# A change to a kernel

A Trainium2 kernel in Tile. Each change is traced through the code before it is run; then its result is given, and at the end why.

## The inputs

From the reference program:

~~~python
D_MODEL = 1024
BATCH = 1
SEQ = 512
DEPTH = 1
DEC_BATCH = 8
DEC_SEQ = 1
PAST_LEN = 256
PAGE_SIZE = 128
HEAD_DIM = 64
DN_HEADS = 8
NSA_HEADS = 8
NSA_KV_HEADS = 2
NSA_GROUP = NSA_HEADS // NSA_KV_HEADS
DN_WIDTH = DN_HEADS * HEAD_DIM
NSA_WIDTH = NSA_HEADS * HEAD_DIM
MIX_WIDTH = DN_WIDTH + NSA_WIDTH
CONV_WIDTH = 4
DN_CONV_DIM = 3 * DN_WIDTH
DN_CHUNK = 64
CMP_BLOCK = 64
SEL_BLOCK = 64
TOP_N = 16
N_LOCAL_BLOCKS = 2
WINDOW = 512
CMP_HIDDEN = 128
Q_BLOCK = 128
NSA_KV_KINDS = 6
MEM_LEN = 256
MEM_HEADS = 4
MEM_HEAD_DIM = D_MODEL // MEM_HEADS
D_FF = 4 * D_MODEL
RMS_EPS = 1e-6
FORCE_SCORE = 1e3
NEG_INF = -1e30
ATTN_SCALE = HEAD_DIM ** -0.5
OFF_DN_QKV = 0
OFF_DN_Z = OFF_DN_QKV + DN_CONV_DIM
OFF_DN_B = OFF_DN_Z + DN_WIDTH
OFF_DN_A = OFF_DN_B + DN_HEADS
OFF_NSA_Q = OFF_DN_A + DN_HEADS
OFF_NSA_KV = OFF_NSA_Q + NSA_WIDTH
OFF_NSA_G = OFF_NSA_KV + NSA_KV_KINDS * NSA_KV_HEADS * HEAD_DIM
IN_COLS = OFF_NSA_G + 3 * NSA_HEADS
~~~

The reference program's inputs, by name, type and shape:

~~~text
x_prompt: float32 [1, 512, 1024]
x_sample: float32 [8, 1, 1024]
mem_prompt: float32 [1, 256, 1024]
cache_nsa_kv: float32 [1, 20, 128, 4, 2, 64]
cache_win_kv: float32 [1, 8, 256, 2, 2, 64]
cache_mem_kv: float32 [1, 8, 256, 2, 4, 256]
state_dn_conv: float32 [1, 8, 3, 1536]
state_dn_rec: float32 [1, 8, 8, 64, 64]
page_table: int32 [8, 2]
ln_mix: float32 [1, 1024]
w_in: float32 [1, 1024, 3368]
dn_conv_w: float32 [1, 4, 1536]
dn_a_log: float32 [1, 8]
dn_dt_bias: float32 [1, 8]
dn_norm: float32 [1, 64]
cmp_pe: float32 [1, 2, 64, 64]
cmp_w1: float32 [1, 2, 4096, 128]
cmp_b1: float32 [1, 2, 128]
cmp_w2: float32 [1, 2, 128, 64]
w_out: float32 [1, 1024, 1024]
ln_mem: float32 [1, 1024]
ln_memkv: float32 [1, 1024]
w_mem_q: float32 [1, 1024, 1024]
w_mem_kv: float32 [1, 1024, 2048]
w_mem_o: float32 [1, 1024, 1024]
ln_ffn: float32 [1, 1024]
w_up: float32 [1, 1024, 4096]
w_down: float32 [1, 4096, 1024]
ln_final: float32 [1024]
~~~

## The kernel

This version passes the check below. Parts that the changes do not touch are left out, as marked.

~~~python
from contextlib import ExitStack
import numpy as np
import concourse.bass as bass
from concourse import mybir
F32 = mybir.dt.float32
F32R = mybir.dt.float32r
BF16 = mybir.dt.bfloat16
I32 = mybir.dt.int32
AF = mybir.ActivationFunctionType
ALU = mybir.AluOpType
AX = mybir.AxisListType
TILE = dict(schedule_with_timeline_sim=True)
# ... lines 13 to 21 left out
def constants():
    c = np.zeros((128, C_COLS), np.float32)
    p = np.arange(128)[:, None]
    f = np.arange(128)[None, :]
# ... lines 26 to 29 left out
    c[:, C_CAU:C_CAU + 128] = np.where(f <= p, 0.0, NEG)
    c[:, C_I64:C_I64 + 64] = p % 64 == f[:, :64]
    q = p + 128 * np.arange(4)[None, :]
    ok = (64 * (np.arange(8) + 1) - 1)[None, None, :] <= q[:, :, None]
    c[:, C_CMPM:C_CMPM + 32] = ok.reshape(128, 32)
    c[:, C_CMPA:C_CMPA + 32] = np.where(ok, 0.0, NEG).reshape(128, 32)
    c[:64, C_HB:C_HB + 8] = p[:64] // 8 == np.arange(8)[None, :]
    c[:64, C_XB:C_XB + 8] = np.where(p[:64] // 8 == np.arange(8)[None, :], 0.0, NEG)
    c[:64, C_XC:C_XC + 32] = np.where(p[:64] // 8 == np.arange(32)[None, :] // 4, 0.0, NEG)
    c[:, C_PP] = np.arange(128)
# ... lines 40 to 47 left out
def win_columns():
    q0, k0, v0, z0, kv0 = 0, 512, 1024, 1536, 2576
    tiles = []
    for nm, base in (("k", k0), ("q", q0), ("v", v0)):
        tiles += [(f"{nm}{j}", dims(base + 128 * j)) for j in range(4)]
    tiles += [("ck", dims(kv0)), ("cv", dims(kv0 + 128)), ("sk", dims(kv0 + 256)), ("wk", dims(kv0 + 512)), ("sv", dims(kv0 + 384)), ("wv", dims(kv0 + 640))]
    for r in range(4):
        tiles.append((f"nq{r}", dims(2064 + 64 * r, 64) + dims(2064 + 64 * (r + 4), 64)))
    tiles += [(f"z{j}", dims(z0 + 128 * j)) for j in range(4)]
    return tiles
# ... lines 58 to 64 left out
def layout(i):
    a = {k: np.asarray(v) for k, v in i.items()}
    def fm(x):
        return x.T.reshape(8, 128, -1).transpose(1, 0, 2)
    def panels(w):
        k, n = w.shape
        return w.reshape(k // 1024, 8, 128, n // 128, 128).transpose(0, 3, 2, 1, 4)
    o = {"consts": constants()}
    xp, xs = a["x_prompt"][0], a["x_sample"][:, 0]
    o["xa"] = fm(xp[:256])
    o["xb"] = fm(np.concatenate([xp[256:], xs], 0))
    o["xm"] = fm(a["mem_prompt"][0])
    w = a["w_in"][0]
    o["w_in"] = np.stack([panels(w[:, c])[0, 0] for _, c in win_columns()])
    o["w_bag"] = w[:, bag_columns()].reshape(8, 128, 40).transpose(1, 0, 2)
    wo = a["w_out"][0]
    rows = list(range(512))
    for h in nsa_heads():
        rows += dims(512 + 64 * h, 64)
    o["w_out"] = panels(wo[rows])[0]
    o["w_mq"] = panels(a["w_mem_q"][0])[0]
    o["w_mo"] = panels(a["w_mem_o"][0])[0]
    o["w_mk"] = panels(a["w_mem_kv"][0][:, :1024])[0]
    o["w_mv"] = a["w_mem_kv"][0][:, 1024:].reshape(4, 2, 128, 2, 512).transpose(3, 0, 2, 1, 4)
    o["w_up"] = panels(a["w_up"][0])[0]
    o["w_dn"] = panels(a["w_down"][0])
# ... lines 91 to 94 left out
    al = np.tile(a["dn_a_log"][0][None, :], (128, 4))
    dt = np.tile(a["dn_dt_bias"][0][None, :], (128, 4))
    o["small"] = np.concatenate(
        g + [a["cmp_b1"][0].T, np.concatenate([dnn, dnn])[:, None], cw, cs, al, dt], 1)
# ... lines 99 to 102 left out
    npg = pages.shape[0]
# ... lines 104 to 106 left out
    o["pages"] = np.concatenate([cmp_, skt, sv], 1)
    o["page_table"] = np.tile(a["page_table"].reshape(1, 16), (128, 1))
    win = a["cache_win_kv"][0]
    o["wkt"] = win[:, :, 0].transpose(2, 3, 0, 1).reshape(128, 8, 256)
    o["wv"] = win[:, :, 1].reshape(8, 2, 128, 128).transpose(2, 0, 1, 3)
# ... lines 112 to 116 left out
    return {k: np.ascontiguousarray(v) for k, v in o.items()}
# ... lines 118 to 122 left out
def unlayout(r):
    y = np.concatenate([r["ya"], r["yb"]], 2).transpose(2, 1, 0).reshape(520, 1024)
    kv = r["kvp"].reshape(6, 2, 64, 520).transpose(3, 0, 1, 2)
    win_s = np.concatenate([r["win_s"].reshape(8, 255, 2, 2, 64), kv[512:, 4:][:, None]], 1)[None]
# ... lines 127 to 131 left out
    out = (
        y[:512].reshape(1, 512, 1024), y[512:].reshape(8, 1, 1024),
        kv[:512, :4].reshape(1, 1, 512, 4, 2, 64), kv[:512, 4:].reshape(1, 1, 512, 2, 2, 64),
        np.concatenate([mk, mv], 1).reshape(1, 1, 256, 2, 4, 256),
        cv[:3].reshape(1, 1, 3, 1536), rp,
        kv[512:, :4].reshape(1, 8, 1, 4, 2, 64), win_s,
        np.concatenate([cs, cv[3:].reshape(8, 1, 1536)], 1).reshape(1, 8, 3, 1536),
        r["rec_s"].transpose(2, 1, 0, 3).reshape(1, 8, 8, 64, 64),
    )
    return tuple(np.ascontiguousarray(x) for x in out)
class Build:
    def __init__(self, tc, I, O, dbg=None):
        self.tc, self.nc, self.I, self.O, self.dbg = tc, tc.nc, I, O, dbg
# ... lines 145 to 148 left out
    def mm(self, out, lhsT, rhs, start=True, stop=True):
        self.nc.tensor.matmul(out, lhsT, rhs, start=start, stop=stop, skip_group_check=True)
    def copy(self, out, in_):
        self.flip ^= 1
        if self.flip:
            self.nc.scalar.copy(out, in_)
        else:
            self.nc.vector.tensor_copy(out, in_)
    def transpose(self, out, in_):
        k = in_.shape[0]
        self.nc.tensor.transpose(out, in_, self.ident[:k, :k])
    def psum(self, tag):
        t = self.ps.tile([128, 512], F32, tag=tag, name=f"ps_{tag}", bufs=1 if tag in "om" else 2)
        return t
    def split(self, hi, lo, x):
        self.nc.scalar.copy(hi, x)
        self.nc.vector.tensor_tensor(lo, x, hi.bitcast(F32), op=ALU.subtract)
    def panel(self, src):
# ... lines 167 to 174 stand in the diff
    def mm3(self, out, ahi, alo, bhi, blo, start, stop):
        self.mm(out, ahi, bhi, start=start, stop=False)
        self.mm(out, ahi, blo, start=False, stop=False)
        self.mm(out, alo, bhi, start=False, stop=stop)
    def gemm(self, w, x, n, k0=8):
        hi, lo = w
        ps = self.psum("g")
        m = hi.shape[2]
# ... lines 183 to 189 stand in the diff
        ws = [(j, self.panel(panels[j])) for j in js]
        for h in range(2):
            for j, w in ws:
                done(j, h, self.gemm(w, xs[h], HN[h]))
    def ssq(self, acc, c, x, n, eng=None):
        nc = self.nc
        eng = eng or nc.gpsimd
        if c == 0:
            nc.scalar.activation(acc[:, :n], x, AF.Square)
# ... lines 199 to 201 left out
        eng.tensor_tensor(acc[:, :n], acc[:, :n], sq[:, :n], op=ALU.add)
    def rstd(self, acc, n, tag="t"):
        nc = self.nc
        ps = self.psum(tag)
        self.mm(ps[:, :n], self.ones[:], acc[:, :n])
# ... lines 207 to 210 left out
    def normed(self, x, n, r, gain, hi, lo):
        nc = self.nc
        for c in range(8):
            y = self.tp.tile([128, 264], F32, tag="xn", name="xn", bufs=3)
# ... lines 215 to 217 left out
            self.split(hi[:, c, :], lo[:, c, :], y[:, :n])
# ... lines 219 to 222 left out
    def run(self):
        tc, nc, I = self.tc, self.nc, self.I
        with ExitStack() as es:
            pool = lambda **k: es.enter_context(tc.tile_pool(**k))
            self.cp = pool(name="cp", bufs=1)
            self.xp = pool(name="xp", bufs=1)
            self.xnp = pool(name="xnp", bufs=1)
            self.wp = pool(name="wp", bufs=3)
            self.tp = pool(name="tp", bufs=2)
            self.ps = pool(name="ps", bufs=2, space=bass.MemoryType.PSUM)
            self.dp = pool(name="dp", bufs=1, space=bass.MemoryType.DRAM)
            self.setup()
            self.mixers()
            self.rest()
    def setup(self):
        nc, I, cp = self.nc, self.I, self.cp
# ... lines 239 to 241 left out
        for c in range(0, 8, 2):
            nc.sync.dma_start(self.xh[0][:, c:c + 2, :], I["xa"][:, c:c + 2, :])
        small = self.small = cp.tile([128, S_COLS], F32, name="small")
        nc.sync.dma_start(small[:], I["small"])
        for c in range(0, 8, 4):
            nc.sync.dma_start(self.xh[1][:, c:c + 4, :], I["xb"][:, c:c + 4, :])
        cst = self.cst = cp.tile([128, C_COLS], F32, name="cst")
        nc.sync.dma_start(cst[:], I["consts"])
# ... lines 250 to 259 left out
        self.xn = []
        for h in range(2):
            n = HN[h]
            acc = self.tp.tile([128, 264], F32, tag="ssq", name="ssq")
            for c in range(8):
                self.ssq(acc, c, self.xh[h][:, c, :], n, nc.vector)
            r = self.rstd(acc, n)
            hl = self.xhl(h)
            self.normed(self.xh[h], n, r, 0, *hl)
            self.xn.append(hl)
    def mixers(self):
        tc, nc, I, O = self.tc, self.nc, self.I, self.O
        with ExitStack() as es:
# ... lines 273 to 276 left out
            tiles = win_columns()
            names = [n for n, _ in tiles]
            panels = [I["w_in"][j] for j in range(len(tiles))]
            self.alloc_dn()
            self.zs = self.mp.tile([128, 4, 8], F32, name="zs")
            self.nq = self.mp.tile([128, 4, 520], F32, name="nq")
            self.nk = {b: self.mp.tile([128, 520], F32, name=f"nk{b}") for b in ("s", "w")}
            self.nv = {b: self.mp.tile([128, 4, 128], F32, name=f"nv{b}") for b in ("s", "w")}
            self.vnew = {b: self.mp.tile([8, 128], F32, name=f"vn{b}") for b in ("s", "w")}
            def done(j, h, ps):
                n = names[j]
                if n == "bag":
                    self.bag(h, ps)
                elif n in ("ck", "cv"):
                    self.cmp_tile("ck cv".split().index(n), h, ps)
                elif n[0] in "kqv" and n[1].isdigit():
                    self.dn_tile(n[0], int(n[1]), h, ps)
                elif n[0] == "z":
                    self.z_tile(int(n[1]), h, ps)
                elif n[:2] == "nq":
                    r = int(n[2])
                    t0 = 256 * h
                    nc.scalar.activation(self.nq[:, r, t0:t0 + HN[h]], ps, AF.Copy, scale=0.125)
                else:
# ... lines 301 to 309 stand in the diff
            self.cmp_hidden(0)
            self.cmp_blocks(1)
            run("q0", "q1")
            run("q2", "q3")
            self.dn_mats()
            self.dn_solve()
            self.cmp_hidden(1)
            run("v0", "v1")
            run("v2", "v3")
            run("sk", "wk")
            run("sv", "wv")
            self.dn_samples()
            run("nq0", "nq1")
# ... lines 323 to 336 stand in the diff
        pg = mp.tile([128, 16], I32, name="pg")
        nc.sync.dma_start(pg[:], I["page_table"])
        self.idx = mp.tile([128, 16], I32, name="idx")
        nc.vector.tensor_scalar(self.idx[:], pg[:], 128.0, self.cst[:, C_PP:C_PP + 1], op0=ALU.mult, op1=ALU.add)
        self.w2 = mp.tile([128, 2, 64], F32, name="w2")
        nc.sync.dma_start(self.w2[:], I["w2"])
    def gather(self, out, k, off):
        self.nc.gpsimd.indirect_dma_start(
            out=out, out_offset=None, in_=self.I["pages"],
            in_offset=bass.IndirectOffsetOnAxis(ap=self.idx[:, k:k + 1], axis=0), element_offset=off)
    def cmp_tile(self, kind, h, ps):
        t0 = 256 * h
        if h == 0:
            self.kvt = getattr(self, "kvt", {})
            self.kvt[kind] = self.ap.tile([128, 520], F32, tag="kv", name="kv")
        self.copy(self.kvt[kind][:, t0:t0 + HN[h]], ps)
# ... lines 353 to 356 left out
    def cmp_blocks(self, kind):
        nc = self.nc
        kv = self.kvt[kind]
        G = self.G = self.xp.tile([128, 81, 32], F32, tag="x", name="G")
        src = kv[:, 0:512].rearrange("p (b k r) -> p b k r", b=8, r=2)
        for g in range(2):
            for par in range(2):
                self.copy(G[64 * par:64 * par + 64, 8 * g:8 * g + 8, :], src[64 * g:64 * g + 64, :, :, par])
        nc.gpsimd.dma_start(G[:, 16, :], self.I["pe"][kind])
        for k in range(16):
            self.gather(G[:, 17 + 4 * k:21 + 4 * k, :].rearrange("p a b -> p (a b)"), k, 128 * kind)
    def cmp_hidden(self, kind):
        nc, mp, ap, G = self.nc, self.mp, self.ap, self.G
        ps1 = self.psum("m")
        for q in range(4):
            w = self.wp.tile([128, 8, 128], F32, tag="raw", name="w1", bufs=2)
            nc.sync.dma_start(w[:], self.I["w1"][kind, q])
# ... lines 374 to 382 left out
        if kind == 0:
# ... lines 384 to 388 left out
            for g in range(2):
                p = slice(64 * g, 64 * g + 64)
# ... lines 391 to 405 left out
    def kv_tile(self, n, h, ps):
        nc, ap = self.nc, self.ap
        t0 = 256 * h
        br = n[0]
        kind = {"sk": 2, "sv": 3, "wk": 4, "wv": 5}[n]
        if n[1] == "k":
            dst = self.nk[br]
        else:
            if h == 0:
                self.kvt[kind] = ap.tile([128, 520], F32, tag="kv", name="kv")
            dst = self.kvt[kind]
        self.copy(dst[:, t0:t0 + HN[h]], ps)
# ... lines 418 to 420 left out
        if n[1] == "v":
# ... lines 422 to 424 left out
            self.copy(self.nv[br][:].rearrange("p c f -> p (c f)"), pt[:])
            pt = self.psum("t")
            self.transpose(pt[0:8, 0:128], dst[:, 512:520])
            self.copy(self.vnew[br][:], pt[0:8, 0:128])
# ... lines 429 to 434 left out
    def decay(self, out, x, dt, al, shape):
        nc = self.nc
        y = self.mp.tile(shape, F32, name=f"dy{shape[0]}")
        l = self.mp.tile(shape, F32, name=f"dl{shape[0]}")
# ... lines 439 to 441 left out
        nc.scalar.activation(l[:], l[:], AF.Ln, bias=self.eps[:shape[0], 1:2])
# ... lines 443 to 445 left out
    def bag(self, h, ps):
        nc, mp, sm = self.nc, self.mp, self.small
        if h == 0:
            self.bt = self.ap.tile([128, 520], F32, tag="pre", name="bt", bufs=3)[0:40]
        bt = self.bt
        self.copy(bt[:, 256 * h:256 * h + HN[h]], ps)
# ... lines 452 to 477 left out
        self.be = mp.tile([128, 2, 32], F32, name="be")
# ... lines 479 to 488 left out
    def alloc_dn(self):
        mp = self.mp
        self.qk = [mp.tile([128, 2, 2, 512], F32, tag=f"qk{i}", name=f"qk{i}") for i in range(2)]
        self.vt = mp.tile([128, 4, 512], F32, name="vt")
        self.kt = mp.tile([128, 4, 512], F32, name="kt")
        self.P = mp.tile([128, 4, 8, 128], F32, name="P")
# ... lines 495 to 500 left out
    def dn_tile(self, kind, j, h, ps):
        nc, ap, sm = self.nc, self.ap, self.small
        ct = {"q": 0, "k": 4, "v": 8}[kind] + j
        if h == 0:
            self.pre = getattr(self, "pre", {})
            pre = self.pre[ct] = ap.tile([128, 515], F32, tag="pre", name="pre", bufs=3)
            nc.gpsimd.memset(pre[:, 0:3], 0.0)
            nc.scalar.copy(pre[:, 3:259], ps)
            return
        pre = self.pre.pop(ct)
        nc.scalar.copy(pre[:, 259:515], ps[:, 0:256])
        nc.scalar.copy(self.cv[:, ct, 3:11], ps[:, 256:264])
        nc.gpsimd.tensor_copy(self.cv[:, ct, 0:3], pre[:, 512:515])
        acc = ap.tile([128, 512], F32, tag="acc", name="acc")
        w = lambda i: sm[:, S_CW + 4 * ct + i:S_CW + 4 * ct + i + 1]
        nc.scalar.activation(acc[:], pre[:, 0:512], AF.Copy, scale=w(0))
        for i in range(1, 4):
            nc.vector.scalar_tensor_tensor(acc[:], pre[:, i:i + 512], w(i), acc[:], op0=ALU.mult, op1=ALU.add)
        s = ap.tile([128, 512], F32, tag="sgm", name="sgm")
        nc.vector.tensor_scalar(s[:], acc[:], -43.0, None, op0=ALU.max)
        self.silu_gate(s[:], None)
        nc.gpsimd.tensor_tensor(acc[:], acc[:], s[:], op=ALU.mult)
        if kind == "v":
            src = acc[:]
        else:
            nc.scalar.activation(s[:], acc[:], AF.Square)
# ... lines 527 to 530 left out
            src = []
            for i in range(2):
                dst = self.qk[i][:, :, "qk".index(kind), 128 * j:128 * j + 128]
                src += [dst[:, 0], dst[:, 1]]
                c2 = lambda x: x[:, 256 * i:256 * i + 256].rearrange("p (c t) -> p c t", c=2)
                nc.vector.scalar_tensor_tensor(dst, c2(acc), 0.125 if kind == "q" else 1.0, c2(s), op0=ALU.mult, op1=ALU.mult)
# ... lines 537 to 539 left out
        for c in range(4):
            self.transpose(pt[:, 128 * c:128 * c + 128], src[c] if kind == "k" else src[:, 128 * c:128 * c + 128])
        pt = pt[:].rearrange("p (c f) -> p c f", c=4)
        if kind == "v":
            self.copy(self.vt[:, :, 128 * j:128 * j + 128], pt)
        else:
            sc = self.ex[:, 1, :, 2 * j:2 * j + 2].unsqueeze(3).to_broadcast([128, 4, 2, 64])
            nc.vector.tensor_tensor(self.kt[:, :, 128 * j:128 * j + 128].rearrange("p c (e d) -> p c e d", e=2),
                                    pt.rearrange("p c (e d) -> p c e d", e=2), sc, op=ALU.mult)
    def dn_decay(self):
        nc, ap, tri = self.nc, self.ap, self.cst[:, C_TRI:C_TRI + 128]
        t4 = tri.unsqueeze(1).to_broadcast([128, 4, 128])
        for c in range(4):
            for g in range(2):
                G = ap.tile([128, 4, 128], F32, tag="DT", name="GT")
# ... lines 555 to 557 left out
                dt = self.P[:, c, 4 * g:4 * g + 4, :]
                nc.scalar.activation(dt.rearrange("p h i -> p (h i)"), E[:], AF.Exp)
                nc.gpsimd.tensor_tensor(dt, dt, t4, op=ALU.mult)
    def dn_mats(self):
        nc, ap, P = self.nc, self.ap, self.P
        self.aqd = self.dp.tile([4, 128, 8, 128], F32, name="aqd")
        for c in range(4):
            AQ = ap.tile([128, 8, 128], F32, tag=("nb", "Xs")[c % 2], name="AQ", bufs=1)
            qT, kT = (self.qk[c // 2][:, c % 2, i, :] for i in range(2))
            for g in range(2):
                for e in range(2):
                    r = slice(64 * e, 64 * e + 64)
                    pk = self.psum("s")
                    for a in range(2):
                        t = slice(128 * (2 * g + a), 128 * (2 * g + a) + 128)
                        self.mm(pk[:, 128 * a:128 * a + 128], kT[r, t], kT[r, t])
                        self.mm(pk[:, 256 + 128 * a:384 + 128 * a], kT[r, t], qT[r, t])
                    hs = slice(4 * g + e, 4 * g + 4, 2)
                    nc.vector.tensor_tensor(AQ[:, hs, :], pk[:, 256:512].rearrange("p (a i) -> p a i", a=2), P[:, c, hs, :], op=ALU.mult)
                    for a in range(2):
                        h = 4 * g + 2 * a + e
                        nc.vector.scalar_tensor_tensor(P[:, c, h, :], pk[:, 128 * a:128 * a + 128], self.sg[:, c, h:h + 1],
                                                       P[:, c, h, :], op0=ALU.mult, op1=ALU.mult)
            nc.gpsimd.dma_start(self.aqd[c], AQ[:])
    def dn_solve(self):
        nc, ap = self.nc, self.ap
        P = self.P[:].rearrange("p c h i -> p (c h) i")
        nb = ap.tile([128, 32, 32], F32, tag="nb", name="nb", bufs=1)
        X = ap.tile([128, 32, 32], F32, tag="Xs", name="Xs", bufs=1)
        blk = [slice(32 * b, 32 * b + 32) for b in range(4)]
        for s in blk:
            nc.vector.transpose(nb[s], P[s, :, s].rearrange("p c i -> p i c"))
# ... lines 590 to 592 left out
        for j in range(31):
# ... lines 594 to 596 left out
            nc.gpsimd.tensor_tensor(tv, nb[:, j + 1:32, j].unsqueeze(2).to_broadcast([128, n, m]),
                                    X[:, j, 0:m].unsqueeze(1).to_broadcast([128, n, m]), op=ALU.mult)
            nc.gpsimd.tensor_tensor(X[:, j + 1:32, 0:m], X[:, j + 1:32, 0:m], tv, op=ALU.subtract)
        for s in blk:
            nc.vector.transpose(P[s, :, s].rearrange("p c i -> p i c"), X[s])
        self.X = X
    def dn_double(self):
        nc, ap, X = self.nc, self.ap, self.X
        P = self.P[:].rearrange("p c h i -> p (c h) i")
        blk = [slice(32 * b, 32 * b + 32) for b in range(4)]
        XB = ap.tile([128, 32, 32], F32, tag="nb", name="XB", bufs=1)
        for s in blk[:3]:
            nc.vector.transpose(XB[s].rearrange("p c j -> p j c"), X[s].rearrange("p i j -> p j i"))
        Y = ap.tile([64, 32, 32], F32, tag="Xs", name="Y", bufs=1)
        nc.scalar.copy(Y[0:32], XB[0:32])
        for k0 in (0, 16):
            for lo in (0, 64):
                pt, pu = self.psum("s"), self.psum("t")
                p, u = (t[:].rearrange("p (c i) -> p c i", c=16) for t in (pt, pu))
                ts = ap.tile([128, 16, 32], F32, tag="acc", name="ts")
                a, b = slice(lo, lo + 32), slice(lo + 32, lo + 64)
                for k in range(16):
                    self.mm(p[b, k, :], P[a, k0 + k, b], XB[a, k0 + k, :])
                self.copy(ts[b], p[b])
                for k in range(16):
                    self.mm(u[a, k, :], ts[b, k, :], P[b, k0 + k, b])
                    if lo == 0:
                        self.mm(u[b, k, :], P[b, k0 + k, b], ts[b, k, :])
                nc.vector.tensor_scalar(P[a, k0:k0 + 16, b], u[a], -1.0, None, op0=ALU.mult)
                if lo == 0:
                    nc.vector.tensor_scalar(Y[b, k0:k0 + 16, :], u[b], -1.0, None, op0=ALU.mult)
        for k1 in (0, 8, 16, 24):
            pt, pu = self.psum("s"), self.psum("t")
            p, u = (t[:].rearrange("p (c i) -> p c i", c=8) for t in (pt, pu))
            ts = ap.tile([128, 8, 64], F32, tag="acc", name="ts2")
            for k in range(8):
                self.mm(p[64:128, k, 0:32], P[0:64, k1 + k, 64:128], Y[0:64, k1 + k, :])
            for k in range(8):
                self.mm(p[64:128, k, 32:64], P[32:64, k1 + k, 64:128], XB[32:64, k1 + k, :])
            self.copy(ts[64:128], p[64:128])
            for k in range(8):
                self.mm(u[0:64, k, :], ts[64:128, k, :], P[64:128, k1 + k, 64:128])
            nc.vector.tensor_scalar(P[0:64, k1:k1 + 8, 64:128], u[0:64], -1.0, None, op0=ALU.mult)
    def head_norm(self, o, P, H, out):
        nc, ap = self.nc, self.ap
        q = ap.tile([128, 512], F32, tag="sgm", name="hq")
        qv = q[:P, 0:64 * H].rearrange("p (h d) -> p h d", h=H)
        m = ap.tile([128, 8], F32, tag="hm", name="hm", bufs=2)
        nc.gpsimd.tensor_tensor(qv, o, o, op=ALU.mult)
        nc.vector.tensor_reduce(m[:P, 0:H], qv, axis=AX.X, op=ALU.add)
        nc.scalar.activation(m[:P, 0:H], m[:P, 0:H], AF.Ln, bias=self.eps[:P, 0:1], scale=1.0 / 64)
        nc.scalar.activation(m[:P, 0:H], m[:P, 0:H], AF.Exp, scale=-0.5)
        nc.vector.tensor_tensor(out, o, m[:P, 0:H].unsqueeze(2).to_broadcast([P, H, 64]), op=ALU.mult)
    def dn_chain(self):
        nc, ap, mp = self.nc, self.ap, self.mp
# ... lines 652 to 656 left out
        def state(c):
            rr = self.vt[:, c, :]
            if c:
                qT, kT = (self.qk[c // 2][:, c % 2, i, :] for i in range(2))
                pk, pq = self.psum("s"), self.psum("t")
                for ps, x in ((pk, kT), (pq, qT)):
                    for p in range(4):
                        self.mm(ps[:, 128 * p:128 * p + 128], x[:, 128 * p:128 * p + 128], S[:, p, :])
                r = ap.tile([128, 512], F32, tag="pre", name="cr", bufs=3)
# ... lines 666 to 671 stand in the diff
                    nc.gpsimd.tensor_tensor(sv, sv, self.ex[r0, 2, c, e:8:2].unsqueeze(2).to_broadcast([64, 4, 64]), op=ALU.mult)
            pv = self.psum("s")
            for h in range(8):
# ... lines 675 to 680 stand in the diff
                self.mm(pu[p0:p0 + 64, 64 * (h // 2):64 * (h // 2) + 64], self.kt[:, c, 64 * h:64 * h + 64], v[:, 64 * h:64 * h + 64])
            for e in range(2):
                r0 = slice(64 * e, 64 * e + 64)
                sv = S[r0, :, 64 * e:64 * e + 64]
                uv = pu[r0, 0:256].rearrange("p (a d) -> p a d", a=4)
                if c:
                    nc.vector.tensor_tensor(sv, sv, uv, op=ALU.add)
                else:
                    nc.vector.tensor_copy(sv, uv)
            if c:
# ... lines 691 to 697 stand in the diff
                self.mm(po[:, 64 * h:64 * h + 64], AQ[:, h, :], vn[c][:, 64 * h:64 * h + 64])
            o = ap.tile([128, 512], F32, tag="sgm", name="co")
            if c:
                nc.vector.tensor_tensor(o[:], po[:], qe[c][:], op=ALU.add)
            else:
                nc.scalar.copy(o[:], po[:])
            self.head_norm(h8(o[:]), 128, 8, h8(o[:]))
            pt = self.psum("t")
# ... lines 706 to 739 stand in the diff
        w = sm[:, S_CW:S_CW + 48].rearrange("p (c j) -> p c j", j=4)
        nc.sync.dma_start(self.O["cs_o"], st[:, :, 1:3, :])
        nc.gpsimd.dma_start(self.O["cv_o"], self.cv[:])
        a = mp.tile([128, 12, 8], F32, name="sa")
        t = mp.tile([128, 12, 8], F32, name="st_")
        eng = nc.gpsimd
# ... lines 746 to 771 left out
    def dn_state(self):
        nc, ap, mp = self.nc, self.ap, self.mp
        q, k, v, kb, dec = self.sample
        nc.sync.dma_start(self.vt[:], self.I["rec"].rearrange("p c b v -> p c (b v)"))
        po = mp.tile([128, 32], F32, name="so")
        i64 = self.cst[:, C_I64:C_I64 + 64].unsqueeze(1).to_broadcast([128, 8, 64])
        for c in range(4):
            R = self.vt[:, c, :].rearrange("p (b v) -> p b v", b=8)
            b8 = slice(8 * c, 8 * c + 8)
            bc = lambda x: x[:, b8].unsqueeze(2).to_broadcast([128, 8, 64])
            t1 = ap.tile([128, 8, 64], F32, tag="DT", name="st1")
            t2 = ap.tile([128, 8, 64], F32, tag="DT", name="st2")
            nc.gpsimd.tensor_tensor(t1[:], R, bc(kb), op=ALU.mult)
            nc.vector.tensor_tensor(t2[:], i64, bc(v), op=ALU.mult)
            nc.vector.tensor_tensor(t1[:], t1[:], t2[:], op=ALU.add)
# ... lines 787 to 789 left out
            nc.vector.tensor_tensor(t2[:], ps[:].rearrange("p (b v) -> p b v", b=8), bc(k), op=ALU.mult)
            nc.vector.tensor_tensor(R, R, t2[:], op=ALU.add)
            ps = self.psum("m")
            for b in range(8):
                for e in range(2):
                    r = slice(64 * e, 64 * e + 64)
                    self.mm(ps[r, b:b + 1], R[r, b, :], q[r, 8 * c + b:8 * c + b + 1])
            nc.vector.tensor_copy(po[:, b8], ps[:, 0:8])
        nc.gpsimd.dma_start(self.O["rec_s"].rearrange("p c b v -> p c (b v)"), self.vt[:])
        t = mp.tile([128, 32], F32, name="sot")
        nc.vector.tensor_tensor(t[:], po[:], po[:], op=ALU.mult)
        ps = self.psum("m")
# ... lines 802 to 804 left out
        nc.vector.tensor_tensor(po[:], po[:], t[:], op=ALU.mult)
        self.osm = mp.tile([128, 4, 8], F32, name="osm")
        nc.vector.scalar_tensor_tensor(self.osm[:].rearrange("p c b -> p (c b)"), po[:], self.small[:, S_DNN:S_DNN + 1],
                                       self.zs[:].rearrange("p c b -> p (c b)"), op0=ALU.mult, op1=ALU.mult)
    def nsa_cmp_prompt(self):
        nc, ap, mp = self.nc, self.ap, self.mp
        ps = self.psum("m")
        for qi in range(4):
            for r in range(4):
                self.mm(ps[:, 64 * qi + 16 * r:64 * qi + 16 * r + 16], self.nq[:, r, 128 * qi:128 * qi + 128], self.kcz[:])
# ... lines 815 to 822 left out
        nc.vector.tensor_tensor(sv, sv, mb, op=ALU.subtract)
# ... lines 824 to 827 left out
        nc.vector.reciprocal(mv, mv)
        nc.vector.tensor_tensor(m[:], m[:], self.sg[:, :, 16:40:3], op=ALU.mult)
        nc.vector.tensor_tensor(sv, sv, mb, op=ALU.mult)
        pt = self.psum("m")
        for qi in range(4):
# ... lines 833 to 839 stand in the diff
        kp = {}
        kpt = self.xp.tile([128, 2, 2, 2, 512], F32R, tag="x", name="kp")
        for x, br in enumerate("sw"):
            for g in range(2):
                t = kp[br, g] = kpt[:, x, g]
                src = self.nk[br][64 * g:64 * g + 64, 0:512]
                for rows in (lo_, up_):
                    nc.scalar.copy(t[rows, 0, :], src)
                for rows in (lo_, up_):
# ... lines 849 to 860 stand in the diff
                self.mm(po[64 * g:64 * g + 64, :], self.vcz[:, 2 * r + g, :], self.pc[:], True, False)
            for x, br in enumerate("sw"):
# ... lines 863 to 873 stand in the diff
                        self.mm(s[:, n - 128:n], self.idb[:], self.caub[:], False, True)
                        m = ap.tile([128, 2], F32, tag="am", name="am", bufs=4)
                        nc.vector.tensor_reduce(m[:, 0:1], s[:, 0:n], axis=AX.X, op=ALU.max, negate=True)
                        nc.scalar.activation(p[:, 0:n], s[:, 0:n], AF.Exp, bias=m[:, 0:1], accum_out=m[:, 1:2])
                        nc.vector.reciprocal(m[:, 1:2], m[:, 1:2])
                        gate = self.sg[:, qi, 16 + 3 * h + 1 + x:16 + 3 * h + 2 + x]
                        nc.vector.tensor_scalar(p[:, 0:n], p[:, 0:n], m[:, 1:2], gate, op0=ALU.mult, op1=ALU.mult)
                        pt = self.psum("t")
                        for j in range(qi + 1):
                            self.transpose(pt[:, 128 * j:128 * j + 128], p[:, 128 * j:128 * j + 128])
                        nc.scalar.copy(t[:, 0:n], pt[:, 0:n])
# ... lines 885 to 904 stand in the diff
                        self.gather(k[:, b // 2, b % 2, 128 * p:128 * p + 128], 2 * b + p, 256)
                for b in range(8):
                    for p in range(2):
                        self.gather(v[b // 4][:, b % 4, p, :], 2 * b + p, 384)
            return k, v
        nc.sync.dma_start(self.O["win_s"], self.I["win"][:, 1:256, :])
# ... lines 911 to 915 left out
        for g in range(2):
            rows = slice(64 * g, 64 * g + 64)
            src = self.nq[rows, :, 512:520].rearrange("p r b -> p b r")
            nc.vector.tensor_copy(qa[rows, :, g:8:2], src)
            for b in range(8):
                nc.vector.tensor_copy(qz[rows, b, 8 * b + g:8 * b + 8:2], self.nq[rows, :, 512 + b])
# ... lines 922 to 933 left out
        po = self.psum("m")
        s = self.psum("s")
        self.mm(s[0:64, 0:32], qaf, self.kcs[:])
        e = ap.tile([64, 32], F32, tag="nc", name="ncm", bufs=1)
        nc.vector.tensor_tensor(e[:], s[0:64, 0:32], self.cst[0:64, C_XC:C_XC + 32], op=ALU.add)
        softmax(e[:], 0)
        pt = self.psum("t")
# ... lines 941 to 947 stand in the diff
            s = self.psum("s")
            for b in range(8):
                self.mm(s[0:64, 0:256], qz[:, b, :], kt[:, b // 2, b % 2, :], b == 0, b == 7)
            self.mm(s[0:64, 256:264], qaf, self.nk[br][:, 512:520])
            e = ap.tile([64, 264], F32, tag="sgm", name="ns")
            nc.scalar.copy(e[:, 0:256], s[0:64, 0:256])
# ... lines 954 to 958 left out
            self.transpose(pt[0:8, 128:192], e[:, 256:264])
            nc.vector.tensor_copy(big[:].rearrange("p a c -> p (a c)"), pt[:, 0:128])
            nc.vector.tensor_copy(new[:], pt[0:8, 128:192])
            self.mm(po[:, 0:64], self.vnew[br][:], new[:], False, False)
            for b in range(8):
# ... lines 964 to 976 stand in the diff
        self.ssq(acc, c, xh[:, c, :], HN[h])
    def rest(self):
        tc, nc, I, O = self.tc, self.nc, self.I, self.O
        X = self.xp.tile([128, 8, 520], F32, tag="x", name="x2")
        self.xh = [X[:, :, 0:256], X[:, :, 256:520]]
        nc.sync.dma_start(self.xh[0], I["xa"])
        nc.sync.dma_start(self.xh[1], I["xb"])
        with ExitStack() as es:
# ... lines 985 to 987 left out
            accs = [self.tp.tile([128, 264], F32, tag="ssq", name="ssq") for _ in range(2)]
            self.gemm_pairs([I["w_out"][j] for j in range(8)], self.xs,
                            lambda j, h, ps: self.residual(self.xh[h], accs[h], j, h, ps))
            xs = self.next_norm(accs, 2)
# ... lines 992 to 995 left out
            self.gemm_pairs([I["w_mq"][j] for j in range(8)], xs, put)
            xs = [self.xhl(h) for h in range(2)]
            self.mem_samples(xs)
            accs = [self.tp.tile([128, 264], F32, tag="ssq", name="ssq") for _ in range(2)]
            self.gemm_pairs([I["w_mo"][j] for j in range(8)], xs,
                            lambda j, h, ps: self.residual(self.xh[h], accs[h], j, h, ps))
            xs = self.next_norm(accs, 3)
        with ExitStack() as es:
            pool = lambda **k: es.enter_context(tc.tile_pool(**k))
            self.ap = pool(name="ap3", bufs=2, reuse_waits="tile")
            for q in range(4):
                hs = [(self.ap.tile([128, 8, HN[h]], F32R, tag=f"hh{h}", name=f"hh{h}"),
                       self.ap.tile([128, 8, HN[h]], F32R, tag=f"hl{h}", name=f"hl{h}")) for h in range(2)]
                def up(j, h, ps):
# ... lines 1010 to 1014 left out
                    self.split(hs[h][0][:, j, :], hs[h][1][:, j, :], s[:, :n])
                self.gemm_pairs([I["w_up"][8 * q + j] for j in range(8)], xs, up)
                if q < 3:
                    dn = lambda j, h, ps: nc.vector.tensor_tensor(self.xh[h][:, j, :], self.xh[h][:, j, :], ps, op=ALU.add)
                else:
                    accs = [self.tp.tile([128, 264], F32, tag="ssq", name="ssq") for _ in range(2)]
                    dn = lambda j, h, ps: self.residual(self.xh[h], accs[h], j, h, ps)
                self.gemm_pairs([I["w_dn"][q, j] for j in range(8)], hs, dn)
            for h in range(2):
                n = HN[h]
                r = self.rstd(accs[h], n)
                for c in range(8):
                    y = self.tp.tile([128, 264], F32, tag="xn", name="y", bufs=3)
# ... lines 1028 to 1030 left out
    def next_norm(self, accs, gain):
        out = []
        for h in range(2):
# ... lines 1034 to 1036 left out
            out.append(hl)
        return out
    def mem_kv(self):
        nc, ap, mp, I = self.nc, self.ap, self.mp, self.I
        xm = [self.wp.tile([128, 4, 256], F32, tag="raw", name="xm", bufs=2) for i in range(2)]
        acc = self.tp.tile([128, 264], F32, tag="ssq", name="ssqm")
        for i in range(2):
            nc.sync.dma_start(xm[i][:], I["xm"][:, 4 * i:4 * i + 4])
        for c in range(8):
            self.ssq(acc, c, xm[c // 4][:, c % 4, :], 256)
        r = self.rstd(acc, 256, "g")
        hi, lo = (mp.tile([128, 8, 256], F32R, tag=f"qk{i}", name=f"xm{i}") for i in range(2))
        self.normed(xm, 256, r, 1, hi, lo)
        self.mkd = self.dp.tile([128, 8, 256], F32, name="mkd")
        self.mvd = self.dp.tile([256, 1024], F32, name="mvd")
        for j in range(8):
            ps = self.gemm(self.panel(I["w_mk"][j]), (hi, lo), 256)
            t = ap.tile([128, 256], F32, tag="kv", name="mkt")
            self.copy(t[:], ps)
            nc.gpsimd.dma_start(self.mkd[:, j, :], t[:])
        for p in range(2):
            pv = [self.psum("g"), self.psum("g")]
            for k4 in range(4):
                whi, wlo = self.panel(I["w_mv"][p, k4])
                for m in range(2):
                    ms = slice(128 * m, 128 * m + 128)
                    for k in range(2):
                        kk = 2 * k4 + k
                        self.mm3(pv[m][:], hi[:, kk, ms], lo[:, kk, ms], whi[:, k, :], wlo[:, k, :], kk == 0, kk == 7)
            for m in range(2):
                fs = slice(512 * p, 512 * p + 512)
                t = ap.tile([128, 512], F32, tag="kv", name="mvt")
                self.copy(t[:], pv[m][:])
# ... lines 1070 to 1072 left out
    def mem_load(self):
        self.mK = []
        for b in range(8):
            t = self.ap.tile([128, 8, 256], F32, tag="mK", name="mK", bufs=4)
            self.nc.sync.dma_start(t[:], self.I["mkt"][b])
            self.mK.append(t)
    def mem_head(self, xs, h):
# ... lines 1080 to 1086 left out
        self.split(k[0][:], k[1][:], kr[:])
        self.split(v[0][:], v[1][:], vr[:])
        for h2 in range(2):
            q = [ap.tile([128, 2, 256], F32R, tag=f"mq{i}", name=f"mq{i}") for i in range(2)]
            self.split(q[0][:], q[1][:], self.qm[:, 2 * h:2 * h + 2, 256 * h2:256 * h2 + 256])
            pT = [ap.tile([128, 2, 256], F32R, tag=f"mp{i}", name=f"mp{i}") for i in range(2)]
            pt = self.psum("t")
            for i in range(2):
                qs = slice(128 * i, 128 * i + 128)
# ... lines 1096 to 1098 left out
                m = ap.tile([128, 2], F32, tag="mm", name="mmx", bufs=4)
# ... lines 1100 to 1106 left out
            self.split(pT[0][:].rearrange("p a b -> p (a b)"), pT[1][:].rearrange("p a b -> p (a b)"), pt[:])
            for d in range(2):
                fs = slice(128 * d, 128 * d + 128)
                po = self.psum("om"[d])
                for mt in range(2):
                    self.mm3(po[:, 0:256], v[0][:, mt, fs], v[1][:, mt, fs], pT[0][:, mt, :], pT[1][:, mt, :], mt == 0, mt == 1)
                self.split(xs[h2][0][:, 2 * h + d, 0:256], xs[h2][1][:, 2 * h + d, 0:256], po[:, 0:256])
    def mem_samples(self, xs):
        nc, ap, mp = self.nc, self.ap, self.mp
# ... lines 1116 to 1122 left out
        self.mem_head(xs, 0)
# ... lines 1124 to 1129 left out
        for b in range(8):
            t = ap.tile([128, 2, 1024], F32, tag="mK", name="mV", bufs=4)
            nc.sync.dma_start(t[:], self.I["mv"][b])
            V.append(t)
# ... lines 1134 to 1146 left out
        for b4 in range(2):
            self.mem_head(xs, 1 + b4)
            po = [self.psum("g"), self.psum("g")]
            for b in range(4):
                for mt in range(2):
                    for f in range(2):
                        self.mm(po[f][32 * b:32 * b + 32, :], pz[:, mt, 4 * b4 + b, :], V[4 * b4 + b][:, mt, 512 * f:512 * f + 512], mt == 0, mt == 1)
            for f in range(2):
                self.copy(os_[b4][:, 512 * f:512 * f + 512], po[f][:])
        self.mem_head(xs, 3)
        for h in range(4):
# ... lines 1158 to 1163 left out
            self.split(xs[1][0][:, 2 * h:2 * h + 2, 256:264], xs[1][1][:, 2 * h:2 * h + 2, 256:264], v)
def kernel(**inputs):
    import concourse.bacc as bacc
    import concourse.tile as tile
    from concourse.bass_utils import run_bass_kernel_spmd
    arrays = layout(inputs)
    nc = bacc.Bacc("TRN2", target_bir_lowering=False, num_devices=1)
    I = {n: nc.dram_tensor(f"in_{n}", a.shape, mybir.dt.from_np(a.dtype), kind="ExternalInput").ap() for n, a in arrays.items()}
    O = {n: nc.dram_tensor(f"out_{n}", s, F32, kind="ExternalOutput").ap() for n, s in OUTS.items()}
    with tile.TileContext(nc, **TILE) as tc:
        Build(tc, I, O).run()
    r = run_bass_kernel_spmd(nc, [{f"in_{n}": a for n, a in arrays.items()}], core_ids=[0])
    return unlayout({n: r.results[0][f"out_{n}"] for n in OUTS})
~~~

## The check

Each version is built for the chip and then run in the instruction-level simulator with its race detector on. The run must end, and the outputs must be finite and agree with the reference within bounds. A version can fail by a data race, a semaphore race, a deadlock, NaN or inf, wrong values, a read of memory that it has not written, or a refusal by the build. The simulator fills memory that was never written with NaN and refuses most reads of bytes that still belong to an earlier tile. Tile gives a tile its slot at its first write; tiles of one tag take their slots in the order in which the code first writes them, while other ready work may be reordered; a deadlock over slots is found when the kernel is built.

## Change 1, to the kernel above

~~~diff
--- before.py
+++ after.py
@@ -167,8 +167,8 @@
         n = src.shape[-1]
         shape = [128, 8, n] if n <= 128 else [128, 2, n]
         raw = self.wp.tile(shape, F32, tag="raw", name="wraw", bufs=2)
-        hi = self.wp.tile(shape, F32R, tag="whi", name="whi")
-        lo = self.wp.tile(shape, F32R, tag="wlo", name="wlo")
+        hi = self.wp.tile(shape, F32R, tag="whi", name="whi", bufs=2)
+        lo = self.wp.tile(shape, F32R, tag="wlo", name="wlo", bufs=2)
         self.nc.sync.dma_start(raw[:], src)
         self.split(hi[:], lo[:], raw[:])
         return hi, lo
@@ -183,7 +183,7 @@
         for k in range(8):
             self.mm3(ps[:m, :n], hi[:, k, :], lo[:, k, :], x[0][:, k, :], x[1][:, k, :], k == 0, k == 7)
         return ps[:m, :n]
-    def gemm_pairs(self, panels, xs, done, group=2):
+    def gemm_pairs(self, panels, xs, done, group=1):
         for i in range(0, len(panels), group):
             self.gemm_group(panels, range(i, min(i + group, len(panels))), xs, done)
     def gemm_group(self, panels, js, xs, done):
@@ -301,9 +301,10 @@
                     self.kv_tile(n, h, ps)
             names.append("bag")
             panels.append(I["w_bag"])
-            def run(*tiles):
-                self.gemm_group(panels, [names.index(t) for t in tiles], self.xn, done)
-            run("bag", "k0", "k1")
+            def run(*tiles, group=1):
+                self.gemm_pairs([panels[names.index(t)] for t in tiles], self.xn, lambda j, h, ps: done(names.index(tiles[j]), h, ps), group)
+            run("bag", "k0", group=2)
+            run("k1")
             self.dn_decay()
             run("ck", "cv")
             run("k2", "k3")
@@ -323,14 +324,22 @@
             run("nq2", "nq3")
             self.dn_double()
             self.nsa_cmp_prompt()
-            self.dn_chain()
-            run("z0", "z1")
-            run("z2", "z3")
+            chain, nsa = self.dn_chain(), self.nsa_prompt()
+            for i, _ in enumerate(chain):
+                if i < 9:
+                    next(nsa)
+                if i in (4, 8):
+                    run(*(("z0", "z1") if i == 4 else ("z2", "z3")))
+            self.dn_gate()
             self.dn_state()
+            samples = self.nsa_samples()
+            for i, _ in enumerate(nsa):
+                if i % 8 == 7:
+                    next(samples, None)
+            for _ in samples:
+                pass
             self.xs = [self.xhl(h) for h in range(2)]
-            samples = self.nsa_samples()
-            self.nsa_prompt(lambda r: r and next(samples))
-            self.dn_out()
+            self.mixed()
             self.mem_kv()
     def load_pages(self):
         nc, I, mp = self.nc, self.I, self.mp
@@ -666,6 +675,7 @@
                 nc.vector.tensor_tensor(h8(r[:]), h8(pk[:]), bc(self.ex[:, 0, c, :]), op=ALU.mult)
                 nc.vector.tensor_tensor(r[:], rr, r[:], op=ALU.subtract)
                 rr = r[:]
+                yield
                 for e in range(2):
                     r0 = slice(64 * e, 64 * e + 64)
                     sv = S[r0, :, 64 * e:64 * e + 64]
@@ -675,6 +685,7 @@
                 self.mm(pv[:, 64 * h:64 * h + 64], self.P[:, c, h, :], rr[:, 64 * h:64 * h + 64])
             v = vn[c] = ap.tile([128, 512], F32, tag="acc", name="cvn")
             nc.vector.tensor_tensor(h8(v[:]), h8(pv[:]), bc(self.sg[:, c, 0:8]), op=ALU.mult)
+            yield
             pu = self.psum("m")
             for h in range(8):
                 p0 = 64 * (h % 2)
@@ -691,7 +702,7 @@
                 q = qe[c] = ap.tile([128, 512], F32, tag="pre", name="cq", bufs=3)
                 nc.vector.tensor_tensor(h8(q[:]), h8(pq[:]), bc(self.ex[:, 0, c, :]), op=ALU.mult)
         def output(c):
-            AQ = ap.tile([128, 8, 128], F32, tag=("nb", "Xs")[c % 2], name="cAQ", bufs=1)
+            AQ = ap.tile([128, 8, 128], F32, tag="nb", name="cAQ", bufs=1)
             nc.sync.dma_start(AQ[:], self.aqd[c])
             po = self.psum("o")
             for h in range(8):
@@ -706,34 +717,41 @@
             for p in range(4):
                 self.transpose(pt[:, 128 * p:128 * p + 128], o[:, 128 * p:128 * p + 128])
             nc.scalar.activation(self.kt[:, c, :], pt[:], AF.Copy, scale=self.small[:, S_DNN:S_DNN + 1])
-        state(0)
+        yield from state(0)
         for c in range(1, 4):
-            state(c)
+            yield from state(c)
             output(c - 1)
+            yield
         output(3)
         for e in range(2):
             r0 = slice(64 * e, 64 * e + 64)
             nc.gpsimd.dma_start(self.O["rec_p"][r0], S[r0, :, 64 * e:64 * e + 64])
-    def dn_out(self):
-        for c in range(4):
-            hi, lo = self.xs[c // 2]
-            t = slice(128 * (c % 2), 128 * (c % 2) + 128)
-            if c == 3:
+    def mixed(self):
+        for h in range(2):
+            hi, lo = self.xs[h]
+            for j in range(4):
+                self.split(hi[:, 4 + j, 0:256], lo[:, 4 + j, 0:256], self.nq[:, j, 256 * h:256 * h + 256])
+            for c in (2 * h, 2 * h + 1):
+                t = slice(128 * (c % 2), 128 * (c % 2) + 128)
+                self.split(hi[:, 0:4, t], lo[:, 0:4, t], self.kt[:, c, :].rearrange("p (a t) -> p a t", a=4))
+            if h:
                 self.split(hi[:, 0:4, 256:264], lo[:, 0:4, 256:264], self.osm[:])
-            self.split(hi[:, 0:4, t], lo[:, 0:4, t], self.kt[:, c, :].rearrange("p (a t) -> p a t", a=4))
+                self.split(hi[:, 4:8, 256:264], lo[:, 4:8, 256:264], self.nqs[:])
     def z_tile(self, j, h, ps):
         nc = self.nc
         n = HN[h]
         if h == 0:
-            self.zt = self.ap.tile([128, 520], F32, tag=("kv", "DT")[j // 2], name="zt")
-        s = self.zt[:, 256 * h:256 * h + n]
+            self.pre["z", j] = self.ap.tile([128, 520], F32, tag=("kv", "DT")[j // 2], name="zt")
+        s = self.pre["z", j][:, 256 * h:256 * h + n]
         nc.vector.tensor_scalar(s, ps, -43.0, None, op0=ALU.max)
         self.silu_gate(s, None)
         nc.vector.tensor_tensor(s, ps, s, op=ALU.mult)
-        o = self.kt[:, 2 * h:2 * h + 2, 128 * j:128 * j + 128]
-        nc.gpsimd.tensor_tensor(o, o, s[:, 0:256].rearrange("p (c t) -> p c t", c=2), op=ALU.mult)
         if h:
             nc.vector.tensor_copy(self.zs[:, j, :], s[:, 256:264])
+    def dn_gate(self):
+        for j in range(4):
+            o = self.kt[:, :, 128 * j:128 * j + 128]
+            self.nc.gpsimd.tensor_tensor(o, o, self.pre.pop(("z", j))[:, 0:512].rearrange("p (c t) -> p c t", c=4), op=ALU.mult)
     def dn_samples(self):
         nc, ap, mp, sm = self.nc, self.ap, self.mp, self.small
         st = sm[:, S_CS:S_CS + 288].rearrange("p (c j b) -> p c j b", j=3, b=8)
@@ -833,7 +851,7 @@
             self.transpose(pt[0:64, 128 * qi:128 * qi + 128], s[:, qi].rearrange("p h n -> p (h n)"))
         self.pc = mp.tile([64, 512], F32, name="pc")
         self.copy(self.pc[:], pt[0:64, :])
-    def nsa_prompt(self, then):
+    def nsa_prompt(self):
         nc, ap, mp = self.nc, self.ap, self.mp
         lo_ = slice(0, 64)
         up_ = slice(64, 128)
@@ -849,12 +867,13 @@
                     nc.vector.tensor_tensor(t[rows, 1, :], src, t[64 * g:64 * g + 64, 0, :].bitcast(F32), op=ALU.subtract)
         for r in range(4):
             qp = []
+            qpt = ap.tile([128, 2, 512], F32R, tag=("Xs", "nb")[r % 2], name="qp", bufs=1)
             for g in range(2):
-                t = ap.tile([128, 512], F32R, tag=("pre", "acc")[g], name=f"qp{g}", bufs=3 - g)
+                t = qpt[:, g]
                 rows, oth = (lo_, up_) if g == 0 else (up_, lo_)
                 src = self.nq[rows, r, 0:512]
-                nc.scalar.copy(t[rows], src)
-                nc.vector.tensor_tensor(t[oth], src, t[rows].bitcast(F32), op=ALU.subtract)
+                nc.scalar.copy(t[rows, :], src)
+                nc.vector.tensor_tensor(t[oth, :], src, t[rows, :].bitcast(F32), op=ALU.subtract)
                 qp.append(t)
             po = self.psum("o")
             for g in range(2):
@@ -863,11 +882,12 @@
                 for qi in range(4):
                     q = slice(128 * qi, 128 * qi + 128)
                     n = 128 * (qi + 1)
-                    i = (qi + x) % 2
-                    p2, t2 = (self.P[:, 2 * i + k].rearrange("p (g a) t -> p g (a t)", g=2) for k in range(2))
+                    ts = []
                     for g in range(2):
                         h = 2 * r + g
-                        p, t = p2[:, g, :], t2[:, g, :]
+                        p = ap.tile([128, 512], F32, tag="np", name="np")
+                        t = ap.tile([128, 512], F32, tag="nt", name="nt")
+                        ts.append(t)
                         s = self.psum("s")
                         self.mm(s[:, 0:n], qp[g][:, q], kp[br, g][:, 0, 0:n], True, False)
                         self.mm(s[:, 0:n], qp[g][:, q], kp[br, g][:, 1, 0:n], False, False)
@@ -885,20 +905,19 @@
                     for j in range(qi + 1):
                         for g in range(2):
                             rows = slice(64 * g, 64 * g + 64)
-                            self.mm(po[rows, q], self.nv[br][:, j, rows], t2[:, g, 128 * j:128 * j + 128], False, x == 1 and j == qi)
-            for h in range(2):
-                hi, lo = self.xs[h]
-                self.split(hi[:, 4 + r, 0:256], lo[:, 4 + r, 0:256], po[:, 256 * h:256 * h + 256])
-            then(r)
+                            self.mm(po[rows, q], self.nv[br][:, j, rows], ts[g][:, 128 * j:128 * j + 128], False, x == 1 and j == qi)
+                    yield
+            nc.scalar.copy(self.nq[:, r, 0:512], po[:])
+            yield
     def nsa_samples(self):
         nc, ap, mp = self.nc, self.ap, self.mp
-        def load(br):
+        def load(x, br):
             k = self.vt[:].rearrange("p c (b t) -> p c b t", b=2)
-            v = [ap.tile([128, 4, 2, 128], F32, tag=("nb", "Xs")[i], name=f"vv{br}", bufs=1) for i in range(2)]
+            v = [self.P[:, 2 * x + i].rearrange("p (a b) t -> p a b t", b=2) for i in range(2)]
             if br == "w":
                 nc.gpsimd.dma_start(k, self.I["wkt"].rearrange("p (c b) t -> p c b t", b=2))
                 for i in range(2):
-                    nc.gpsimd.dma_start(v[i][:], self.I["wv"][:, 4 * i:4 * i + 4])
+                    nc.gpsimd.dma_start(v[i], self.I["wv"][:, 4 * i:4 * i + 4])
             else:
                 for b in range(8):
                     for p in range(2):
@@ -941,7 +960,7 @@
         self.transpose(pt[0:32, 0:64], e[:])
         nc.vector.tensor_copy(cm[:], pt[0:32, 0:64])
         self.mm(po[:, 0:64], self.vcs[:], cm[:], True, False)
-        loaded = load("s")
+        loaded = load(0, "s")
         yield
         for x, br in enumerate("sw"):
             kt, vv = loaded
@@ -964,13 +983,12 @@
                 for p in range(2):
                     self.mm(po[:, 8 * b:8 * b + 8], vv[b // 4][:, b % 4, p, :], big[:, p, 8 * b:8 * b + 8], False, x + p == 2)
             if x == 0:
-                loaded = load("w")
+                loaded = load(1, "w")
                 yield
-        pv = po[:, 0:64].rearrange("p (b r g) -> p r g b", b=8, r=4)
-        hi, lo = self.xs[1]
+        self.nqs = mp.tile([128, 4, 8], F32, name="nqs")
         for g in range(2):
             rows = slice(64 * g, 64 * g + 64)
-            self.split(hi[rows, 4:8, 256:264], lo[rows, 4:8, 256:264], pv[rows, :, g, :])
+            nc.vector.tensor_copy(self.nqs[rows], po[rows, 0:64].rearrange("p (b r g) -> p r g b", b=8, r=4)[:, :, g, :])
         yield
     def residual(self, xh, acc, c, h, ps):
         self.nc.vector.tensor_tensor(xh[:, c, :], xh[:, c, :], ps, op=ALU.add)
~~~

### Trace

1. Hunks in order, without judgement.
- `panel`: tags `whi` and `wlo` go from the pool's 3 slots to 2.
- `gemm_pairs`: default `group=1`.
- `run`: goes through `gemm_pairs` with a sublist; `("bag","k0")` becomes a pair, with `k1` run after it.
- `mixers` tail: `dn_chain` and `nsa_prompt` become generators advanced in turn; z tiles run at i = 4 and 8; `dn_gate` and `mixed` are new.
- `state`: two yields, the first only for c > 0. `output`: `cAQ` always on tag `nb`.
- `dn_chain` end: `yield from`, and one yield after each `output(c - 1)`.
- `mixed`, `z_tile`, `dn_gate`: z tiles are kept in `self.pre["z", j]`; the gate is applied later; splits into `xs` move to the end.
- `nsa_prompt`: `qp` on `Xs`/`nb`; `p`, `t` on new tags `np`, `nt`; a yield per (x, qi); `po` copied to `self.nq`.
- `nsa_samples`: V goes into `self.P[:, 2x+i]`; the result goes to `nqs`.

2. `panel` slots. Does two-slot `whi` starve a group? `gemm_group` builds all panels of its group first; the largest group is 2, for `run("bag", "k0", group=2)`. Two live panels fit two slots. `mem_kv` holds one panel at a time.

3. `run` indices. `done(names.index(tiles[j]), h, ps)` gets j as position in the sublist, because `gemm_pairs` passes `range(i, ...)` over `[panels[names.index(t)] for t in tiles]`. For `("z2","z3")`, j = 1 gives `z3`. Correct. `names` and `panels` both have `bag` appended before the first call.

4. Generator counts. `state(0)` yields once, since the first yield sits under `if c`. Each c = 1, 2, 3 gives two yields plus the one after `output(c - 1)`. That makes i = 0..9:
- i=0 v of state 0
- i=1 r of state 1, i=2 v of state 1, i=3 after `output(0)`
- i=4 r of state 2, i=5 v of state 2, i=6 after `output(1)`
- i=7 r of state 3, i=8 v of state 3, i=9 after `output(2)`.

`output(3)` runs as the generator ends. `nsa_prompt` yields 2 × 4 + 1 = 9 per r, so the nine `next(nsa)` calls at i = 0..8 trace exactly r = 0, the `scalar.copy(self.nq[:, 0, 0:512], po[:])` landing at i = 8. The other 27 yields fall in the second loop; i = 7, 15, 23 advance `samples` three times, matching its three yields.

5. PSUM under the interleaving. `psum` gives `bufs=1 if tag in "om" else 2`, so tag `o` has one slot, `t` and `s` two; 2+2+2+1+1 is all eight banks. Who uses `o`? `nsa_prompt` does `po = self.psum("o")` per r and writes it with `self.mm(po[64 * g:64 * g + 64, :], self.vcz..., True, False)` before its first yield, thus at i = 0. `output(c)` also does `po = self.psum("o")`. The first output is traced between i = 2 and i = 3, six `next(nsa)` calls before the r = 0 accumulator is read out.

6. Does `output(0)` get the slot otherwise? The order of first writes on `o` is nsa r=0, `output(0)`, `output(1)`, and so on. nsa's `po` is still accumulated into by `self.mm(po[rows, q], ...)` for the remaining (x, qi) and its last reader is the copy at i = 8. So the matmul `self.mm(po[:, 64 * h:...], AQ[:, h, :], vn[c]...)` of `output(0)` must wait for that copy. Waiting alone is no fault, since other work may pass; the question is whether nsa r=0 can finish without `output(0)`.

7. Tag `t`. `output(0)` then does `pt = self.psum("t")`, whose first write is the transpose of `o`, itself `nc.scalar.copy(o[:], po[:])` followed by `head_norm`. So this first write needs the blocked `po`. At i = 3 nsa's fourth step (x = 0, qi = 3) does `pt = self.psum("t")` for g = 0 and 1. Tiles of one tag are first written in code order, so these come after the `pt` of `output(0)`. Their transposes feed `ts[g]`, which feeds `self.mm(po[rows, q], self.nv[br]..., ts[g]...)`, which must precede the copy that frees `o`.

The ring is: nsa `po` release ← nsa step at i=3 ← its `t` tile ← first write of `output(0)`'s `t` tile ← `output(0)`'s `po` ← nsa `po` release. Nothing outside the ring breaks it: a second free `t` slot does not help, because order, not space, holds the tile back.

8. Second ring, on `acc`. The old line `bufs=3 - g` gave `acc` two slots, which agrees with two live `cvn` tiles. `vn[2]` needs the slot of `vn[0]`, last read in `output(0)`. State 2's S update needs `vn[2]`, and `pk` of state 3 (tag `s`) needs S. nsa's `s` tiles at i = 7 follow that `pk` in code order. Again nsa r=0 cannot finish. The pool's default for `ap` is in left-out lines, but step 7 does not use it.

9. Was it open before? Old code called `self.dn_chain()` to its end before `nsa_prompt`, so `o` was never held across another user. Samples hold `m` across yields, yet nsa uses only `o`, `s`, `t`, and `pu` of the chain and `dn_state` end before samples start; no ring there.

10. Remaining places.
- `nb`/`Xs`: r=0 `qp` is on `Xs`, `cAQ` on `nb`; r=1 `qp` on `nb` begins after `output(3)`. No crossing.
- `pq` holds one `t` slot over two nsa steps, but `q` needs only `pq` and `ex`, so it can run early.
- `DT`: `zt` 2 and 3 are last read in `dn_gate`, before `st1`.
- `self.P[:, 2x+i]` is [128, 8, 128], viewed as [128, 4, 2, 128]; it is overwritten only after the chain's reads, ordered by tile dependencies.
- `nqs` is written on both 64-row halves before `mixed`.
- Space: `np` and `nt` add 4 × 2 KiB; `whi` and `wlo` give back 2 × 4 KiB.

11. Weighing. The ring of step 7 depends only on the one-slot tag `o` and on code order in tag `t`, so every schedule meets it, and it would be found while slots are being assigned, before any value is computed. No other fault turned up. The forecast is a deadlock over PSUM slots at build.

Verdict before the run: it deadlocks (chance of passing: 6 in 100).

### Result

The version deadlocked.

~~~text
DeadlockException: Deadlock detected!
Tile x2_5442 (needed by I-5443, InstDMACopy from kernel.py::1000) is waiting for a slot of tag 'x' of pool 'xp' (bufs=1); all of that tag's slots are held by kp_2841.
Tile qp_4224 (needed by I-4225, InstTensorCopy from kernel.py::875) is waiting for a slot of tag 'Xs' of pool 'ap' (bufs=1); all of that tag's slots are held by qp_2858.
Tile cAQ_3325 (needed by I-3326, InstDMACopy from kernel.py::706) is waiting for a slot of tag 'nb' of pool 'ap' (bufs=1); all of that tag's slots are held by cAQ_3018.
Tile ps_o_3020 (needed by I-3021, InstMatmult from kernel.py::150) is waiting for a slot of tag 'o' of pool 'ps' (bufs=1); all of that tag's slots are held by ps_o_2863.
Tile np_3099 (needed by I-3107, InstActivation from kernel.py::897) is waiting for a slot of tag 'np' (without tag= or offset=, a tile's tag is its name) of pool 'ap' (bufs=2); all of that tag's slots are held by np_3044, np_3061.
Tile ps_s_3267 (needed by I-3268, InstMatmult from kernel.py::150) is waiting for a slot of tag 's' of pool 'ps' (bufs=2); all of that tag's slots are held by ps_s_3101, ps_s_3115.
Tile wraw_5006 (needed by I-5009, InstDMACopy from kernel.py::172) is waiting for a slot of tag 'raw' of pool 'wp' (bufs=2); all of that tag's slots are held by xm_4938, xm_4939.
Tile xm1_4971 (needed by I-4975, InstTensorTensor from kernel.py::165) is waiting for a slot of tag 'qk1' of pool 'mp' (bufs=1); all of that tag's slots are held by qk1_233.
Tile xn_4984 (needed by I-4985, InstTensorScalarPtr from kernel.py::216) is waiting for a slot of tag 'xn' (without tag= or offset=, a tile's tag is its name) of pool 'tp' (bufs=3); all of that tag's slots are held by xn_4972, xn_4976, xn_4980.
If the tiles on a line above must be live at the same time, raise bufs= for their tag or give some of them another tag.
  line 1191, in kernel: with tile.TileContext(nc, **TILE) as tc:
~~~

## Trying a fix

Step 7 found it: ps_o_3020, the accumulator of output(0), waits for the single slot of tag o, held by ps_o_2863 of nsa_prompt at r = 0. The waits of np_3099 and cAQ_3325 follow. The output needs a bank that nothing holds across chain yields: tag m.

~~~diff
--- before.py
+++ after.py
@@ -705,5 +705,5 @@
             AQ = ap.tile([128, 8, 128], F32, tag="nb", name="cAQ", bufs=1)
             nc.sync.dma_start(AQ[:], self.aqd[c])
-            po = self.psum("o")
+            po = self.psum("m")
             for h in range(8):
                 self.mm(po[:, 64 * h:64 * h + 64], AQ[:, h, :], vn[c][:, 64 * h:64 * h + 64])
~~~

On tag m, pu is read before output begins, and samples take the tag only after the chain ends. In code order no printed tag then exceeds its slots: pq plus one pt fill t, two cvn fill acc. That frees vn[0] and the ring of step 8 as well. The PSUM total stays at eight banks. What remains is a use of m, kv or DT in left-out lines, SBUF space for np and nt, or a value fault hidden until now. Chance of passing: 88 in 100.

The patched version passed the check.

The pass confirms that moving `output`'s `po` to tag `m` cures the fault: the held `o` slot is no longer wanted by the chain. The patched version was not run on a chip. All of the change stays; given up is the overlap of `output`'s accumulator with the chain's `pu`, which now share one slot. The two `acc` slots in the forecast rest on a left-out pool default.

## Why change 1 failed

The rule that decides the case is the stated one: tiles of one tag are first written in code order. A one-slot tile held across a yield therefore stops a later user of its tag, and where that user must finish before it can write a tile of another shared tag, whatever follows in that tag stops too, even with a slot free there. It is a deadlock when the holder needs one of the stopped tiles to finish. Before the change `self.dn_chain()` ran to its end before `nsa_prompt`, so the two users of `o` never overlapped.

On a chip. The build stops while the instructions are being ordered, so no program exists and nothing reaches a chip.

The trace in hindsight. Steps 5 to 7 decided it and hold: the blocked `o` tile of `output(0)` blocks its `t` tile, and the nsa step behind that in tag `t` cannot finish. The message has no line for tag `t`; that link rests on the rule about code order, and it fits `np_3044` and `np_3061` still being held.

Step 8's ring through `acc` does not show in the message, which has no wait on that tag. No run tested it alone, and it too starts from the blocked `output(0)`, so the patched version does not have it. Its two `acc` slots were inferred from `bufs=3 - g`, since the pool's default is left out. The pass settles step 10's points on `nb`, `Xs`, `self.P` and space for this check.

To carry over. When two generators are interleaved, list each tag whose slots one of them can fill across a yield, one-slot tags first, and see whether the other takes it; then follow the blocked tile through every other shared tag, because first writes within a tag keep code order.
